# Interleaving the PEER query products and key scores with the expert weighing on the Tensor engine, with a matching reorder on the Scalar engine

A Trainium2 kernel in raw Bass, reviewed for correctness before it was run.

## The reference

~~~python
import jax, jax.numpy as jnp
from jax import lax
import numpy as np
D_MODEL = 1024
BATCH = 1
SEQ = 256
DEPTH = 1
D_FF = 2816
PLE_DIM = 256
HG_HEADS = 4
HG_KDIM = 128
HG_VDIM = 128
HG_FDIM = HG_HEADS * HG_KDIM
HG_WIDTH = HG_HEADS * HG_VDIM
CHUNK = 64
MLA_HEADS = 4
Q_LORA = 256
KV_LORA = 128
NOPE_DIM = 128
ROPE_DIM = 64
V_DIM = 128
QK_DIM = NOPE_DIM + ROPE_DIM
MLA_WIDTH = MLA_HEADS * V_DIM
QBLOCK = 128
ROPE_THETA = 10000.0
MIX_WIDTH = HG_WIDTH + MLA_WIDTH
IN_SIZES = (HG_FDIM, HG_FDIM, HG_WIDTH, HG_WIDTH, Q_LORA, KV_LORA, ROPE_DIM)
IN_WIDTH = sum(IN_SIZES)
EPS = 1e-6
def rms_norm(x, g):
    xf = x.astype(jnp.float32)
    y = xf * lax.rsqrt(jnp.mean(xf * xf, axis=-1, keepdims=True) + EPS)
    return (y * g.astype(jnp.float32)).astype(x.dtype)
def swiglu(x, w_gate, w_up, w_down):
    return (jax.nn.silu(x @ w_gate) * (x @ w_up)) @ w_down
def apply_rope(x, cos, sin):
    x1, x2 = jnp.split(x.astype(jnp.float32), 2, axis=-1)
    return jnp.concatenate([x1 * cos - x2 * sin, x2 * cos + x1 * sin], axis=-1).astype(x.dtype)
def hgrn2_chunkwise(q, log_f, k, v):
    B, S, H, DK = q.shape
    DV = v.shape[-1]
    n_chunks = S // CHUNK
    def to_chunks(t):
        return t.reshape(B, n_chunks, CHUNK, H, t.shape[-1]).transpose(1, 0, 3, 2, 4)
    causal = jnp.tril(jnp.ones((CHUNK, CHUNK), dtype=bool))[:, :, None]
    def step(state, inp):
        q_c, g_c, k_c, v_c = inp
        b = jnp.cumsum(g_c, axis=2)
        diff = b[:, :, :, None, :] - b[:, :, None, :, :]
        decay = jnp.exp(jnp.where(causal, diff, -jnp.inf))
        scores = jnp.einsum('bhtd,bhsd,bhtsd->bhts', q_c, k_c, decay)
        o = (jnp.einsum('bhts,bhsv->bhtv', scores, v_c)
             + jnp.einsum('bhtd,bhdv->bhtv', q_c * jnp.exp(b), state))
        b_last = b[:, :, -1:, :]
        state = (state * jnp.exp(b_last)[:, :, 0, :, None]
                 + jnp.einsum('bhsd,bhsv->bhdv', k_c * jnp.exp(b_last - b), v_c))
        return state, o
    s0 = jnp.zeros((B, H, DK, DV), jnp.float32)
    _, o = lax.scan(step, s0, tuple(map(to_chunks, (q, log_f, k, v))))
    return o.transpose(1, 0, 3, 2, 4).reshape(B, S, H, DV)
def causal_block_attention(q, k, v):
    S = q.shape[2]
    scale = QK_DIM ** -0.5
    outs = []
    for j in range(S // QBLOCK):
        lo, hi = j * QBLOCK, (j + 1) * QBLOCK
        s = jnp.einsum('bhqd,bhkd->bhqk', q[:, :, lo:hi], k[:, :, :hi]).astype(jnp.float32) * scale
        mask = (lo + jnp.arange(QBLOCK))[:, None] >= jnp.arange(hi)[None, :]
        s = jnp.where(mask, s, -jnp.inf)
        pr = jax.nn.softmax(s, axis=-1).astype(v.dtype)
        outs.append(jnp.einsum('bhqk,bhkv->bhqv', pr, v[:, :, :hi]))
    return jnp.concatenate(outs, axis=2)
def first_inputs(seed: int = 0) -> dict:
    key = jax.random.key(seed)
    ks = jax.random.split(key, 24)
    def w(k, shape, fan_in):
        return jax.random.normal(k, shape, jnp.float32) * fan_in ** -0.5
    def gain(k, shape):
        return 1.0 + 0.02 * jax.random.normal(k, shape, jnp.float32)
    offsets = jax.random.randint(ks[2], (BATCH, 1), 0, 1024, dtype=jnp.int32)
    positions = offsets + jnp.arange(SEQ, dtype=jnp.int32)[None, :]
    return {
        "x": jax.random.normal(ks[0], (BATCH, SEQ, D_MODEL), jnp.float32),
        "p": jax.random.normal(ks[1], (DEPTH, BATCH, SEQ, PLE_DIM), jnp.float32),
        "positions": positions,
        "ln_ffn1": gain(ks[3], (DEPTH, D_MODEL)),
        "w1_gate": w(ks[4], (DEPTH, D_MODEL, D_FF), D_MODEL),
        "w1_up": w(ks[5], (DEPTH, D_MODEL, D_FF), D_MODEL),
        "w1_down": w(ks[6], (DEPTH, D_FF, D_MODEL), D_FF),
        "ln_mix": gain(ks[7], (DEPTH, D_MODEL)),
        "w_in": w(ks[8], (DEPTH, D_MODEL, IN_WIDTH), D_MODEL),
        "hg_lb_logits": 0.5 * jax.random.normal(ks[9], (DEPTH + 1, HG_FDIM), jnp.float32),
        "hg_out_norm": gain(ks[10], (DEPTH, HG_HEADS, HG_VDIM)),
        "q_a_norm": gain(ks[11], (DEPTH, Q_LORA)),
        "w_q_up": w(ks[12], (DEPTH, Q_LORA, MLA_HEADS * QK_DIM), Q_LORA),
        "kv_a_norm": gain(ks[13], (DEPTH, KV_LORA)),
        "w_kv_up": w(ks[14], (DEPTH, KV_LORA, MLA_HEADS * (NOPE_DIM + V_DIM)), KV_LORA),
        "w_out": w(ks[15], (DEPTH, MIX_WIDTH, D_MODEL), MIX_WIDTH),
        "ln_ffn2": gain(ks[16], (DEPTH, D_MODEL)),
        "w2_gate": w(ks[17], (DEPTH, D_MODEL, D_FF), D_MODEL),
        "w2_up": w(ks[18], (DEPTH, D_MODEL, D_FF), D_MODEL),
        "w2_down": w(ks[19], (DEPTH, D_FF, D_MODEL), D_FF),
        "ln_ple": gain(ks[20], (DEPTH, D_MODEL)),
        "w_ple_gate": w(ks[21], (DEPTH, D_MODEL, D_MODEL), D_MODEL),
        "w_ple_proj": w(ks[22], (DEPTH, PLE_DIM, D_MODEL), PLE_DIM),
        "ln_final": gain(ks[23], (D_MODEL,)),
    }
def first_block(x, p, positions, ln_ffn1, w1_gate, w1_up, w1_down, ln_mix, w_in,
              hg_lb_logits, hg_out_norm, q_a_norm, w_q_up, kv_a_norm, w_kv_up, w_out,
              ln_ffn2, w2_gate, w2_up, w2_down, ln_ple, w_ple_gate, w_ple_proj, ln_final):
    B, S, _ = x.shape
    split_at = [int(v) for v in np.cumsum(IN_SIZES)[:-1]]
    lower_bounds = jnp.cumsum(jax.nn.softmax(hg_lb_logits.astype(jnp.float32), axis=0), axis=0)
    half = ROPE_DIM // 2
    inv_freq = ROPE_THETA ** (-jnp.arange(half, dtype=jnp.float32) / half)
    ang = positions.astype(jnp.float32)[..., None] * inv_freq
    cos, sin = jnp.cos(ang), jnp.sin(ang)
    h = x
    for i in range(DEPTH):
        h = h + 0.5 * swiglu(rms_norm(h, ln_ffn1[i]), w1_gate[i], w1_up[i], w1_down[i])
        u = rms_norm(h, ln_mix[i]) @ w_in[i]
        hq, hf, hi_, hg, cq, ckv, kr = jnp.split(u, split_at, axis=-1)
        lb = lower_bounds[i]
        f_raw = hf.astype(jnp.float32)
        log_f = jnp.log(lb + (1.0 - lb) * jax.nn.sigmoid(f_raw))
        k_in = (1.0 - lb) * jax.nn.sigmoid(-f_raw)
        o_hg = hgrn2_chunkwise(
            hq.astype(jnp.float32).reshape(B, S, HG_HEADS, HG_KDIM),
            log_f.reshape(B, S, HG_HEADS, HG_KDIM),
            k_in.reshape(B, S, HG_HEADS, HG_KDIM),
            hi_.astype(jnp.float32).reshape(B, S, HG_HEADS, HG_VDIM)).astype(h.dtype)
        o_hg = rms_norm(o_hg, hg_out_norm[i]).reshape(B, S, HG_WIDTH) * jax.nn.silu(hg)
        q = (rms_norm(cq, q_a_norm[i]) @ w_q_up[i]).reshape(B, S, MLA_HEADS, QK_DIM)
        q_nope, q_rope = jnp.split(q, [NOPE_DIM], axis=-1)
        q_rope = apply_rope(q_rope, cos[:, :, None, :], sin[:, :, None, :])
        kv = (rms_norm(ckv, kv_a_norm[i]) @ w_kv_up[i]).reshape(B, S, MLA_HEADS, NOPE_DIM + V_DIM)
        k_nope, v = jnp.split(kv, [NOPE_DIM], axis=-1)
        k_rope = apply_rope(kr, cos, sin)
        k_rope = jnp.broadcast_to(k_rope[:, :, None, :], (B, S, MLA_HEADS, ROPE_DIM))
        qf = jnp.concatenate([q_nope, q_rope], axis=-1).transpose(0, 2, 1, 3)
        kf = jnp.concatenate([k_nope, k_rope], axis=-1).transpose(0, 2, 1, 3)
        o_mla = causal_block_attention(qf, kf, v.transpose(0, 2, 1, 3))
        o_mla = o_mla.transpose(0, 2, 1, 3).reshape(B, S, MLA_WIDTH)
        h = h + jnp.concatenate([o_hg, o_mla], axis=-1) @ w_out[i]
        h = h + 0.5 * swiglu(rms_norm(h, ln_ffn2[i]), w2_gate[i], w2_up[i], w2_down[i])
        gate = jax.nn.sigmoid(rms_norm(h, ln_ple[i]) @ w_ple_gate[i])
        h = h + gate * (p[i].astype(h.dtype) @ w_ple_proj[i])
    return rms_norm(h, ln_final)
POOL_GROUPS = 4
POOL_WINDOWS = (2, 4, 8, 16)
POOL_GROUP_W = 128
POOL_W = POOL_GROUPS * POOL_GROUP_W
POOL_OUT_GROUP_W = D_MODEL // POOL_GROUPS
ATTN_HEADS = 16
HEAD_DIM = 64
ATTN_W = ATTN_HEADS * HEAD_DIM
Q_BLOCK = 128
N_BRANCH = 2
IN_W = POOL_W + 3 * ATTN_W + ATTN_HEADS + N_BRANCH * D_MODEL
PEER_HEADS = 8
N_KEYS = 128
N_EXPERTS = N_KEYS * N_KEYS
PEER_HALF = 128
PEER_KEY_DIM = 2 * PEER_HALF
PEER_TOPK = 16
TOK_CHUNK = 128
N_MOD = 6
NEG_INF = -1e30
def rmsnorm(x, g):
    xf = x.astype(jnp.float32)
    y = xf * lax.rsqrt(jnp.mean(xf * xf, axis=-1, keepdims=True) + EPS)
    return (y * g.astype(jnp.float32)).astype(x.dtype)
def modulate(h, shift, scale):
    return h * (1.0 + scale[:, None, :]) + shift[:, None, :]
def causal_pool_mixer(u, w_pool, pool_scale):
    B, S, _ = u.shape
    ug = u.reshape(B, S, POOL_GROUPS, POOL_GROUP_W)
    cs = jnp.cumsum(ug.astype(jnp.float32), axis=1)
    pos = jnp.arange(S)
    means = []
    for g, w in enumerate(POOL_WINDOWS):
        csg = cs[:, :, g]
        lag = jnp.pad(csg, ((0, 0), (w, 0), (0, 0)))[:, :S]
        cnt = jnp.minimum(pos + 1, w).astype(jnp.float32)[None, :, None]
        means.append((csg - lag) / cnt)
    pooled = jnp.stack(means, axis=2).astype(u.dtype) - ug
    y = jnp.einsum('bsgc,gcd->bsgd', pooled, w_pool).reshape(B, S, D_MODEL)
    return y * pool_scale
def forgetting_attention(q, k, v, log_f):
    B, S, H, Dh = q.shape
    F = jnp.transpose(jnp.cumsum(log_f.astype(jnp.float32), axis=1), (0, 2, 1))
    scale = Dh ** -0.5
    outs = []
    for i in range(S // Q_BLOCK):
        q0 = i * Q_BLOCK
        L = q0 + Q_BLOCK
        s = jnp.einsum('bqhd,bkhd->bhqk', q[:, q0:L], k[:, :L],
                       preferred_element_type=jnp.float32) * scale
        s = s + F[:, :, q0:L, None] - F[:, :, None, :L]
        qpos = q0 + jnp.arange(Q_BLOCK)
        kpos = jnp.arange(L)
        s = jnp.where(kpos[None, :] <= qpos[:, None], s, NEG_INF)
        p = jax.nn.softmax(s, axis=-1).astype(v.dtype)
        outs.append(jnp.einsum('bhqk,bkhd->bqhd', p, v[:, :L]))
    return jnp.concatenate(outs, axis=1).reshape(B, S, H * Dh)
def peer_ffn(h, w_query, sub_keys, expert_u, expert_v):
    B, S, D = h.shape
    q = jnp.einsum('bsd,dk->bsk', h, w_query).reshape(B, S, PEER_HEADS, 2, PEER_HALF)
    sc = jnp.einsum('bshpc,hpnc->bshpn', q, sub_keys,
                    preferred_element_type=jnp.float32)
    s1, i1 = lax.top_k(sc[..., 0, :], PEER_TOPK)
    s2, i2 = lax.top_k(sc[..., 1, :], PEER_TOPK)
    cand_s = (s1[..., :, None] + s2[..., None, :]).reshape(B, S, PEER_HEADS, PEER_TOPK * PEER_TOPK)
    cand_i = (i1[..., :, None] * N_KEYS + i2[..., None, :]).reshape(B, S, PEER_HEADS, PEER_TOPK * PEER_TOPK)
    top_s, sel = lax.top_k(cand_s, PEER_TOPK)
    idx = jnp.take_along_axis(cand_i, sel, axis=-1)
    gates = jax.nn.softmax(top_s, axis=-1).astype(h.dtype)
    T = B * S
    n_chunks = T // TOK_CHUNK
    hc = h.reshape(n_chunks, TOK_CHUNK, D)
    ic = idx.reshape(n_chunks, TOK_CHUNK, PEER_HEADS, PEER_TOPK)
    gc = gates.reshape(n_chunks, TOK_CHUNK, PEER_HEADS, PEER_TOPK)
    def chunk(args):
        xc, ec, wc = args
        u = expert_u[ec]
        a = jax.nn.gelu(jnp.einsum('cd,chkd->chk', xc, u), approximate=False) * wc
        return jnp.einsum('chk,chkd->cd', a, expert_v[ec])
    out = lax.map(chunk, (hc, ic, gc))
    return out.reshape(B, S, D)
def second_inputs(seed: int = 0) -> dict:
    key = jax.random.key(seed)
    ks = jax.random.split(key, 20)
    nrm = jax.random.normal
    d = D_MODEL
    x = nrm(ks[0], (BATCH, SEQ, d), jnp.float32)
    c = nrm(ks[1], (BATCH, d), jnp.float32)
    w_mod = nrm(ks[2], (DEPTH, d, N_MOD * d), jnp.float32) * (0.5 * d ** -0.5)
    b_mod = nrm(ks[3], (DEPTH, N_MOD * d), jnp.float32) * 0.02
    norm1_g = 1.0 + 0.02 * nrm(ks[4], (DEPTH, d), jnp.float32)
    w_in = nrm(ks[5], (DEPTH, d, IN_W), jnp.float32) * d ** -0.5
    b_f = jax.random.uniform(ks[6], (DEPTH, ATTN_HEADS), jnp.float32, 1.0, 4.0)
    w_pool = nrm(ks[7], (DEPTH, POOL_GROUPS, POOL_GROUP_W, POOL_OUT_GROUP_W), jnp.float32) * POOL_GROUP_W ** -0.5
    pool_scale = 1.0 + 0.02 * nrm(ks[8], (DEPTH, d), jnp.float32)
    w_out = nrm(ks[9], (DEPTH, d, d), jnp.float32) * d ** -0.5
    norm2_g = 1.0 + 0.02 * nrm(ks[10], (DEPTH, d), jnp.float32)
    peer_w_query = nrm(ks[11], (DEPTH, d, PEER_HEADS * PEER_KEY_DIM), jnp.float32) * d ** -0.5
    peer_sub_keys = nrm(ks[12], (DEPTH, PEER_HEADS, 2, N_KEYS, PEER_HALF), jnp.float32) * PEER_HALF ** -0.5
    peer_u = nrm(ks[13], (DEPTH, N_EXPERTS, d), jnp.float32) * d ** -0.5
    peer_v = nrm(ks[14], (DEPTH, N_EXPERTS, d), jnp.float32) * PEER_HEADS ** -0.5
    final_g = 1.0 + 0.02 * nrm(ks[15], (d,), jnp.float32)
    return {"x": x, "c": c, "w_mod": w_mod, "b_mod": b_mod, "norm1_g": norm1_g,
            "w_in": w_in, "b_f": b_f, "w_pool": w_pool, "pool_scale": pool_scale,
            "w_out": w_out, "norm2_g": norm2_g, "peer_w_query": peer_w_query,
            "peer_sub_keys": peer_sub_keys, "peer_u": peer_u, "peer_v": peer_v,
            "final_g": final_g}
def second_block(x, c, w_mod, b_mod, norm1_g, w_in, b_f, w_pool, pool_scale, w_out,
              norm2_g, peer_w_query, peer_sub_keys, peer_u, peer_v, final_g):
    B, S, D = x.shape
    for l in range(DEPTH):
        mod = jnp.einsum('bd,de->be', c, w_mod[l]) + b_mod[l]
        sh1, sc1, gt1, sh2, sc2, gt2 = jnp.split(mod, N_MOD, axis=-1)
        h = modulate(rmsnorm(x, norm1_g[l]), sh1, sc1)
        z = jnp.einsum('bsd,de->bse', h, w_in[l])
        o = 0
        u_pool = z[..., o:o + POOL_W]; o += POOL_W
        q = z[..., o:o + ATTN_W].reshape(B, S, ATTN_HEADS, HEAD_DIM); o += ATTN_W
        k = z[..., o:o + ATTN_W].reshape(B, S, ATTN_HEADS, HEAD_DIM); o += ATTN_W
        v = z[..., o:o + ATTN_W].reshape(B, S, ATTN_HEADS, HEAD_DIM); o += ATTN_W
        f_logit = z[..., o:o + ATTN_HEADS]; o += ATTN_HEADS
        g_a = jax.nn.sigmoid(z[..., o:o + D]); o += D
        g_b = jax.nn.sigmoid(z[..., o:o + D])
        y_a = causal_pool_mixer(u_pool, w_pool[l], pool_scale[l])
        log_f = jax.nn.log_sigmoid((f_logit + b_f[l]).astype(jnp.float32))
        y_b = forgetting_attention(q, k, v, log_f)
        y = g_a * y_a + g_b * y_b
        x = x + gt1[:, None, :] * jnp.einsum('bsd,de->bse', y, w_out[l])
        h2 = modulate(rmsnorm(x, norm2_g[l]), sh2, sc2)
        x = x + gt2[:, None, :] * peer_ffn(h2, peer_w_query[l], peer_sub_keys[l], peer_u[l], peer_v[l])
    return rmsnorm(x, final_g)
def setup_inputs(seed=0):
    out = dict(first_inputs(seed))
    for name, value in second_inputs(seed + 1).items():
        if name != "x":
            out[name + "_2"] = value
    return out
def reference(
    x, p, positions, ln_ffn1, w1_gate, w1_up, w1_down, ln_mix, w_in, hg_lb_logits, hg_out_norm,
    q_a_norm, w_q_up, kv_a_norm, w_kv_up, w_out, ln_ffn2, w2_gate, w2_up, w2_down, ln_ple,
    w_ple_gate, w_ple_proj, ln_final, c_2, w_mod_2, b_mod_2, norm1_g_2, w_in_2, b_f_2, w_pool_2,
    pool_scale_2, w_out_2, norm2_g_2, peer_w_query_2, peer_sub_keys_2, peer_u_2, peer_v_2,
    final_g_2,
):
    x = first_block(
        x, p, positions, ln_ffn1, w1_gate, w1_up, w1_down, ln_mix, w_in, hg_lb_logits,
        hg_out_norm, q_a_norm, w_q_up, kv_a_norm, w_kv_up, w_out, ln_ffn2, w2_gate, w2_up,
        w2_down, ln_ple, w_ple_gate, w_ple_proj, ln_final,
    )
    return second_block(
        x, c_2, w_mod_2, b_mod_2, norm1_g_2, w_in_2, b_f_2, w_pool_2, pool_scale_2, w_out_2,
        norm2_g_2, peer_w_query_2, peer_sub_keys_2, peer_u_2, peer_v_2, final_g_2,
    )
_drawn_inputs = setup_inputs
def setup_inputs(seed=0):
    import zlib
    import numpy as np
    out = dict(_drawn_inputs(seed))
    spreads = {}
    factors = {'ln_ffn1': 4.16,
     'ln_mix': 2.889,
     'hg_out_norm': 4.942,
     'q_a_norm': 8.0,
     'kv_a_norm': 7.815,
     'ln_ffn2': 5.098,
     'ln_ple': 64.0,
     'norm1_g_2': 4.739,
     'pool_scale_2': 6.008,
     'norm2_g_2': 31.832,
     'final_g_2': 7.905}
    for name, (base, spread) in spreads.items():
        noise = np.random.default_rng([zlib.crc32(name.encode()), seed]).standard_normal(out[name].shape)
        drawn = base * np.exp(spread * noise) if base else spread * noise
        out[name] = __import__('jax').numpy.asarray(drawn.astype(out[name].dtype))
    for name, factor in factors.items():
        out[name] = (out[name] * factor).astype(out[name].dtype)
    return out
~~~

## The kernel before

This version passed the check below.

Parts that the change does not touch are left out, as marked.

~~~python
from contextlib import ExitStack
import numpy as np
import concourse.bass as bass
from concourse import mybir
P = 128
T = 256
TB = T // P
D = 1024
C = D // P
FF = 2816
FC = FF // P
FB = FF // T
HH = 4
ROPE = 64
QK = 128 + ROPE
AH = 16
AD = 64
PH = 8
NK = 128
TK = 16
EPS = 1e-6
SLOT = C * T
TILE = SLOT // 2
RAW = 2
TILES = 4
BANKS = 4
MODS = 6 * D // T
MOD_RING = 2
NEG = -3.0e38
LEVELS = 7
SLOTS = 16
GROUP = 4
GROUPS = TK // GROUP
FEW = 4
DIAGS = 8
UNITS = PH * TB
ARENA = 18608
AHEAD = 2
F32 = mybir.dt.float32
F32R = mybir.dt.float32r
I32 = mybir.dt.int32
U32 = mybir.dt.uint32
ALU = mybir.AluOpType
ACT = mybir.ActivationFunctionType
AX = mybir.AxisListType.X
S_FFN1 = 0
S_DOWN1 = S_FFN1 + 2 * FB
S_IN = S_DOWN1 + C
N_IN = 10
S_OUT = S_IN + N_IN
S_FFN2 = S_OUT + 4
S_DOWN2 = S_FFN2 + 2 * FB
S_PLE = S_DOWN2 + C
S_IN2 = S_PLE + 4
N_IN2 = 22
S_OUT2 = S_IN2 + N_IN2
S_PQ = S_OUT2 + 4
S_END = S_PQ + PH
DOWN_SLOTS = C * FC // (2 * C)
def weight_slot(n):
    return n + (DOWN_SLOTS - C) * ((n >= S_IN) + (n >= S_PLE))
W_END = weight_slot(S_END)
def tiles_after(n):
    for first in (S_DOWN1, S_DOWN2):
        if first <= n < first + C:
            return 2 * weight_slot(first) + -(-FC * (n - first + 1) // C)
    return 2 * weight_slot(n) + 2
def on_vector(tile):
    n = tile // 2
    if weight_slot(S_IN2 + 2) <= n < weight_slot(S_OUT2 + 2):
        return True
    busy = any(weight_slot(lo) <= n < weight_slot(hi) for lo, hi in ((S_IN + 2, S_OUT + 2), (S_OUT2 + 2, S_PQ)))
    busy = busy or n in (weight_slot(S_DOWN1) + 2, weight_slot(S_DOWN2) + 2)
    return tile % 2 == 0 and not busy
def low_part(tile):
    mine = on_vector(tile)
    return "low_dve" if mine else "low_pool", sum(on_vector(t) == mine for t in range(tile + 1))
def pick_groups(j):
    sizes = [GROUP] * GROUPS if j < UNITS - 1 else [GROUP, 2, 2, 2, 2, 1, 1, 1, 1]
    return [(q, sum(sizes[:q]), size) for q, size in enumerate(sizes)]
def tensor_order():
    def weighs(first, upto):
        return [("weigh", g) for g in range(first, upto)]
    def queries(first, upto):
        return [("query", hd) for hd in range(first, upto)]
    return queries(0, PH) + weighs(0, UNITS * TK)
def query_home(hd):
    return 6 + hd if hd < RAW else hd - RAW
def row_homes():
    homes = [(buffer, None) for buffer in range(PH, SLOTS)]
    for step, n in tensor_order():
        homes.append((query_home(n), ("queried", n + 2)) if step == "query" else (homes[n][0], ("weighed", n + 1)))
    return homes[:UNITS * TK]
HOMES = row_homes()
LOOPED = 1
assert all(HOMES[g][0] == HOMES[g - TK][0] for g in range((LOOPED + 1) * TK, UNITS * TK))
def rows_landed(g):
    buffer = HOMES[g][0]
    return f"landed_rows{buffer}", 16 * sum(b == buffer for b, _ in HOMES[:g + 1])
def columns(widths):
    at, out = 0, {}
    for name, width in widths:
        out[name] = (at, at + width)
        at += width
    return out, at
VEC, N_VEC = columns([("ffn1", C), ("mix", C), ("ffn2", C), ("ple", C), ("final1", C), ("norm1", C),
                      ("norm2", C), ("pool_scale", C), ("hg_norm", HH), ("q_a", 2), ("kv_a", 1),
                      ("lb", 2 * HH), ("c", C), ("b_mod", 6 * C), ("b_f", 1)])
CON, N_CON = columns([("ident", P), ("swap", ROPE), ("causal", 2 * P), ("iota", TK), ("inv_freq", 1),
                      ("is_value", 1), ("not_value", 1), ("sel_q", AH), ("sel_k", AH)])
SMALL, N_SMALL = columns([("w_q_up", 2 * HH * QK), ("w_kv_up", HH * 2 * P), ("w_ple", 2 * D),
                          ("w_pool", 4 * T)])
class Chain:
    def __init__(self, eng, sem, apart):
        self.eng, self.sem, self.waited, self.n, self.turn = eng, sem, apart, 0, 0
    def __call__(self, ins, apart=False):
        self.n += 1
        ins.then_inc(self.sem, 1)
        self.eng.wait_ge(self.sem, self.turn + self.n)
        if apart:
            self.apart()
    def apart(self):
        self.eng.sem_inc(self.waited, 1)
    def loop(self, i, per):
        self.turn, self.start, self.per = i * per, self.n, per
    def end(self, turns):
        assert self.n - self.start == self.per, (self.n - self.start, self.per)
        self.n, self.turn = self.start + turns * self.per, 0
def program(nc, a, out):
    with ExitStack() as ctx:
        sems = {}
        def S(name):
            if name not in sems:
                sems[name] = ctx.enter_context(nc.semaphore(name))
            return sems[name]
        def sb(name, shape, dt=F32):
            return ctx.enter_context(nc.sbuf_tensor(name, shape, dt))
        ps = ctx.enter_context(nc.psum_tensor("ps", [P, 8, 512], F32))
        ring = sb("ring", [P, RAW, SLOT])
        vec = sb("vec", [P, N_VEC])
        con = sb("con", [P, N_CON])
        small = sb("small", [P, N_SMALL])
        keys = sb("keys", [P, 2 * PH, P])
        with nc.sbuf_tensor("rows_l", [P, 2 * D], F32) as rows_l:
            pass
        lev_mask = sb("lev_mask", [P, LEVELS + 1, P], I32)
        inv_count = sb("inv_count", [P, 4, T])
        h = sb("h", [P, C, T])
        sq = sb("sq", [P, C, T])
        ones = sb("ones", [P, P])
        zeros = sb("zeros", [P, P])
        pT = sb("pT", [P, 2, T])
        eps = sb("eps", [P, 2])
        mod = sb("mod", [P, 6 * C])
        coef = sb("coef", [P, 4 * C])
# ... lines 156 to 158 left out
        with nc.sbuf_tensor("rows_s", [P, 2 * D], F32) as rows_s:
# ... lines 160 to 165 left out
        with nc.sbuf_tensor("rows_w", [P, 4, 2 * D], F32) as rows_w:
# ... lines 167 to 169 left out
        with nc.sbuf_tensor("rows_x", [P, 2, 2 * D], F32) as rows_x:
# ... lines 171 to 173 left out
        with nc.sbuf_tensor("arena", [P, ARENA], F32) as arena:
# ... lines 175 to 234 left out
        h2 = e["h2"].rearrange("p (b n) -> p b n", b=TB)
        gtrow, fgrow = small[:, PH * 512:PH * 512 + D], e["qT"]
        gtb = inv_count[:, :, :].rearrange("p g t -> p (g t)").rearrange("p (c t) -> p c t", c=C)
        rows_a = heads(e["rows"], 6)
        out_rows = h[:, :, :].rearrange("p c t -> p (c t)").rearrange("p (b n) -> p b n", b=TB)
        scores = small[:, 0:PH * 512].rearrange("p (h b n) -> p h b n", h=PH, b=TB)
        squares = scores[:, 0:4, 0, :]
        def pair(r):
# ... lines 243 to 275 left out
        def _(sp):
# ... lines 277 to 293 left out
            def load_later(i):
# ... lines 295 to 299 left out
                if i == 3:
                    sp.dma_start(inv_count[:, :, :].rearrange("p g t -> p (g t)"),
                                 a["inv_count"].partition_broadcast(P).rearrange("p a t -> p (a t)")
                                 ).then_inc(S("small_landed"), 16)
                if i == 5:
# ... lines 305 to 346 left out
            for hd in range(RAW):
                load(weight_slot(S_PQ + hd))
            for hd in range(2 * RAW, PH):
                load_query(hd)
            sp.wait_ge(S("out_ready"), 1)
# ... lines 352 to 356 left out
        def _(pe):
# ... lines 358 to 366 left out
            def features(n, turn=0, split_at=None, between=None, halves=(0, 1)):
                r = bank(n, turn)
                for t in halves:
# ... lines 370 to 372 left out
                    for k in range(C):
                        if split_at is not None and t == 0:
                            pe.wait_ge(S("high_x"), split_at * C + k + 1)
                        mm(to, hi[:, k, :], nh[:, k, :], start=(k == 0), stop=False)
                        mm(to, lo[:, k, :], nh[:, k, :], start=False, stop=False)
                    for k in range(C):
                        if split_at is not None and t == 0:
                            pe.wait_ge(S("low_x"), split_at * C + k + 1)
                        last = mm(to, hi[:, k, :], nl[:, k, :], start=False, stop=(k == C - 1))
                    last.then_inc(S("tiles_done"), 1)
                    if between and t == 0:
                        between()
            def tokens(n):
# ... lines 386 to 417 left out
            def square_sum(m, c):
                pe.wait_ge(S("squared"), m * C + c + 1)
                if c == 0 and m:
                    pe.wait_ge(S("std_ready"), m)
                last = sums_of_tokens(4, sq, c)
# ... lines 423 to 430 left out
            def swiglu(n, mod, blocks_before, m, split_at):
# ... lines 432 to 443 left out
                for j in range(C):
                    r = bank(first + j)
                    to = ps[:, r, 0:T]
                    for k in range(FC):
                        if j == 0 and (k == 0 or k == FC - 2):
                            pe.wait_ge(S("low_gu"), blocks_before + FB - (k == 0))
                        at = j * FC + k
# ... lines 451 to 689 left out
            for base, step in ((S_IN2, features), (S_IN2 + 4, features), (S_IN2 + 8, tokens)):
                for j in range(4):
                    if base == S_IN2 and j == 0:
                        step(base, split_at=5)
                    else:
                        step(base + j)
                    if base == S_IN2 and j == 1:
                        plain_spread()
                        forget()
# ... lines 699 to 779 left out
            def first_scores(b):
                pe.wait_ge(S("queries_copied"), b + 1)
                for p in range(2):
                    last = mm(ps[:, 6 + b, p * P:(p + 1) * P], qT[:, p, b * P:(b + 1) * P], keys[:, p, :],
                              start=True, stop=True)
                last.then_inc(S("key_scores"), 1)
            def first_query():
                w = query_weights(0)
                for b in range(TB):
                    cols = slice(b * P, (b + 1) * P)
                    for k in range(C):
                        if b == 0:
                            pe.wait_ge(S("shifted"), C + k + 1)
                        for t in range(2):
                            last = mm(ps[:, first_banks[b], t * P:(t + 1) * P], w[t][:, k, :], sq[:, k, cols],
                                      start=False, stop=(k == C - 1), skip_group_check=True)
                        if b == 1 and k == 1:
                            first_scores(0)
                    last.then_inc(S("queried"), 1)
            def query(hd, between):
                w = query_weights(hd)
                r = bank(S_PQ + hd)
                for t in range(2):
                    for k in range(C):
                        last = mm(pair(r)[:, t, :], w[t][:, k, :], sq[:, k, :], start=(k == 0), stop=(k == C - 1))
                    if t == 0:
                        between()
                last.then_inc(S("queried"), 1)
            def key_scores(hd):
                r = (S_PQ + hd) % BANKS
                pe.wait_ge(S("queries_copied"), hd + 2)
                for b in range(TB):
                    for p in range(2):
                        last = mm(ps[:, r, (2 * b + p) * P:(2 * b + p + 1) * P], qT[:, hd % 2 * 2 + p, b * P:(b + 1) * P],
                                  keys[:, 2 * hd + p, :], start=True, stop=True)
                last.then_inc(S("key_scores"), 1)
            turned = 0
            def turn_around(src, n):
                nonlocal turned
                if turned == 0:
                    pe.wait_ge(S("first_copied"), 1)
                elif turned == 1:
                    pe.wait_ge(S("banks_freed"), S_PQ + 1)
                else:
                    pe.wait_ge(S("turned_copied"), turned - 1)
                b, half = n // 2, n % 2
                for c in range(4):
                    last = nc.tensor.transpose(ps[:, 6 + turned % 2, c * P:(c + 1) * P],
                                               src[:, half * 4 + c, b * P:(b + 1) * P], ident)
                last.then_inc(S("turned"), 1)
                turned += 1
            def turn_residual():
                pe.wait_ge(S("banks_freed"), S_END)
                for b in range(TB):
                    for c in range(C):
                        last = nc.tensor.transpose(ps[:, 2 * b + c // 4, (c % 4) * P:(c % 4 + 1) * P],
                                                   h[:, c, b * P:(b + 1) * P], ident)
                last.then_inc(S("residual_turned"), 1)
            def weigh(acc, j, k, rows, first=False):
                pe.wait_ge(S("diagonals"), j * TK + (k + 1))
                half = mm(ps[:, acc, :], diagonal(k), rows[:, D:D + 512], start=first, stop=False,
                          skip_group_check=True)
                if k == TK - 1:
                    half.then_inc(S("half_weighed"), 1)
                mm(ps[:, acc + 1, :], diagonal(k), rows[:, D + 512:2 * D], start=first, stop=False,
                   skip_group_check=True).then_inc(S("weighed"), 1)
            def weigh_unit(acc, j, opens=False):
                for k in range(TK):
                    weigh(acc, j, k, expert_rows(LOOPED * TK + k), opens and k == 0)
            assert TK % SLOTS == 0 and TK % DIAGS == 0
            first_query()
            for step, n in tensor_order():
                if step == "weigh" and n < LOOPED * TK:
                    weigh(4, n // TK, n % TK, expert_rows(n), n == 0)
                    if n == 3:
                        key_scores(PH - 1)
                if step == "query" and n == 1:
                    query(1, lambda: first_scores(1))
                    for part in range(2):
                        turn_around(sq, part)
                    pe.wait_ge(S("gate_columns"), 1)
                    for part in range(2):
                        turn_around(gtb, part)
                if step == "query" and n >= 2:
                    query(n, lambda: key_scores(n - 1))
                    if n == 2:
                        for part in range(2, 4):
                            turn_around(sq, part)
            turn_residual()
            pe.wait_ge(S("turned_copied"), 6)
            with pe.Fori(LOOPED, PH) as j:
                weigh_unit(4, j)
            weigh_unit(6, PH, opens=True)
            with pe.Fori(PH + 1, 2 * PH) as j:
                weigh_unit(6, j)
        @block.scalar
        def _(act):
            fn = nc.scalar.activation
            own = Chain(act, S("act_own"), S("act_waited"))
            act.dma_start(vec[:, :], a["vec"]).then_inc(S("vec_landed"), 16)
            act.dma_start(con[:, :], a["con"]).then_inc(S("con_landed"), 16)
            act.dma_start(posi[:, :], a["pos"].partition_broadcast(ROPE).rearrange("p a t -> p (a t)")
                          ).then_inc(S("pos_landed"), 16)
            def square(m, c):
                if m == 0:
                    act.wait_ge(S(f"x_landed{c // (C // 2)}"), 16)
                else:
                    n = {1: S_DOWN1, 2: S_OUT, 3: S_DOWN2, 4: S_PLE, 5: S_OUT2}[m] + (c if m in (1, 3) else c // 2)
                    product(n)
                    act.wait_ge(S("banks_freed"), n + 1)
                if m:
                    act.wait_ge(S("sum_ready"), m)
                scale = coef[:, 3 * C + c:3 * C + c + 1] if m == 4 else 1.0
                fn(sq[:, c, :], h[:, c, :], ACT.Square, scale=scale).then_inc(S("squared"), 1)
            def plain_square(c):
                fn(ga[:, c, :], h[:, c, :], ACT.Square).then_inc(S("plain_squared"), 1)
            def load_root():
                fn(std[:, 1, 4:5], eps[:, 0:1], ACT.Sqrt)
            def root(m):
                act.wait_ge(S("sum_ready"), m + 1)
                fn(std[:, 0, 0:TB], ps[:, 4, 0:T:P], ACT.Sqrt, bias=eps[:, 1:2] if m == 4 else eps[:, 0:1], scale=1.0 / D
                   ).then_inc(S("std_ready"), 1)
            def shift(k, first):
                for c in range(C if k == 0 else 0):
                    act.wait_ge(S("scaled"), c + 1)
                    fn(nh[:, c, :], sq[:, c, :], ACT.Identity, bias=mod[:, first + c:first + c + 1]
                       ).then_inc(S("high_x"), 1)
                if k == 0:
                    act.wait_ge(S("low_x"), 6 * C)
                for c in range(C):
                    act.wait_ge(S("scaled"), k * C + c + 1)
                    fn(sq[:, c, :], sq[:, c, :], ACT.Identity, bias=mod[:, first + c:first + c + 1]
                       ).then_inc(S("shifted"), 1)
            def high(tile, turn=0):
                slot = tile // 2
                if tile % 2 == 0:
                    act.wait_ge(S(f"landed{slot % RAW}"), turn * (16 // RAW) + 16 * (slot // RAW + 1))
                if tile >= TILES:
                    act.wait_ge(S("tiles_done"), turn * 2 + (tile - TILES + 1))
                at = (tile % 2) * TILE
                fn(whi[:, tile % TILES, :], ring[:, slot % RAW, at:at + TILE], ACT.Copy).then_inc(S("high_w"), 1)
            tile = 0
            def highs(n, turn=0):
                nonlocal tile
                while tile < min(n, 2 * weight_slot(S_PQ)):
# ... lines 925 to 951 left out
            def gate(n, b, before, turn=0):
                product(n, turn)
                if not (isinstance(b, int) and b + before == 0):
                    act.wait_ge(S("low_gu"), b + before)
                fn(silu[:, :, :], pair(n % BANKS), ACT.Silu).then_inc(S("silu_ready"), 1)
# ... lines 957 to 1088 left out
            for dst, base in ((qp, S_IN2), (kp, S_IN2 + 4)):
                for j in range(4):
# ... lines 1091 to 1093 left out
                    copied(base + j, fn(dst[AD:P, 4 * j + 1:4 * j + 4:2, :], src[AD:P, :, :], ACT.Copy))
                    if base == S_IN2 and j == 2:
                        act.wait_ge(S("decay_abs"), 1)
                        own(fn(fl[0:96, 1, :], fl[0:96, 1, :], ACT.Exp))
# ... lines 1098 to 1149 left out
                nonlocal turned
                act.wait_ge(S("turned"), turned + 1)
                fn(to, ps[:, 6 + turned % 2, :], ACT.Copy).then_inc(S("turned_copied"), 1)
                turned += 1
            def first_out(b):
                act.wait_ge(S("queried"), b + 1)
                fn(qT[:, 0:2, b * P:(b + 1) * P], heads(ps[:, (S_PQ % BANKS, 5)[b], 0:T], 2), ACT.Copy
                   ).then_inc(S("queries_copied"), 1)
                act.wait_ge(S("key_scores"), b + 1)
                fn(scores[:, 0, b, :], ps[:, 6 + b, 0:T], ACT.Copy).then_inc(S(("first_copied", "banks_freed")[b]), 1)
            def query_out(hd):
                act.wait_ge(S("queried"), hd + 2)
                if hd >= 2:
                    act.wait_ge(S("key_scores"), hd)
                fn(qT[:, hd % 2 * 2:hd % 2 * 2 + 2, :], pair((S_PQ + hd) % BANKS), ACT.Copy
                   ).then_inc(S("queries_copied"), 1)
            def scores_out(hd):
                act.wait_ge(S("key_scores"), hd + 2)
                fn(scores[:, hd, :, :].rearrange("p b n -> p (b n)"), ps[:, (S_PQ + hd) % BANKS, :], ACT.Copy
                   ).then_inc(S("banks_freed"), 1)
            def activate(j, q, first, size):
                u = unit(j)
                act.wait_ge(S("dotted"), j * TK + first + size)
                fn(u["act"][:, first:first + size], u["dots"][:, first:first + size], ACT.Gelu
                   ).then_inc(S("gelu_ready"), 1)
                act.wait_ge(S("weights"), j * GROUPS + q + 1)
                for k in range(first, first + size):
                    g = j * TK + k
                    if g >= DIAGS:
                        act.wait_ge(S("weighed"), g - DIAGS + 1)
                    fn(diagonal(g), ident, ACT.Copy, scale=u["w"][:, k:k + 1]).then_inc(S("diagonals"), 1)
            def finish(b):
                if b == 1:
                    fn(lb[:, 7, 3:4], eps[:, 0:1], ACT.Sqrt)
                for x in range(2):
                    at = slice(x * 512, (x + 1) * 512)
                    act.wait_ge(S("summed"), 2 * b + x + 1)
                    fn(squares[:, 2 * x:2 * x + 2, :], out_rows[:, b, at].rearrange("p (k n) -> p k n", k=2), ACT.Square,
                       accum_out=lb[:, 4 + b, x:x + 1]
                       ).then_inc(S("squares_summed"), 1)
                act.wait_ge(S("squares_summed"), 2 * b + 2)
                act.wait_ge(S("first_half"), b + 1)
                fn(lb[:, 6 + b, 0:1], lb[:, 4 + b, 1:2], ACT.Sqrt, bias=lb[:, 6 + b, 2:3], scale=1.0 / D
                   ).then_inc(S("last_std"), 1)
            act.wait_ge(S("banks_freed"), S_PQ)
            first_out(0)
            first_out(1)
            query_out(1)
            for n in range(2):
                turned_out(h2[:, 0, n * 512:(n + 1) * 512])
            for n in range(2):
                turned_out(gtrow[:, n * 512:(n + 1) * 512])
            scores_out(1)
            gate_exp(0)
            query_out(2)
            for n in range(2):
                turned_out(h2[:, 1, n * 512:(n + 1) * 512])
            scores_out(2)
            gate_exp(1)
            fn(lb[:, 7, 3:4], eps[:, 0:1], ACT.Gelu)
            query_out(3)
            scores_out(3)
            query_out(4)
            activate(0, 0, 0, GROUP)
            scores_out(4)
            query_out(5)
            activate(0, 1, GROUP, GROUP)
            scores_out(5)
            query_out(6)
            scores_out(6)
            query_out(7)
            scores_out(7)
            act.dma_start(fgrow, a["final_g"].partition_broadcast(P).rearrange("p a t -> p (a t)")
                          ).then_inc(S("final_landed"), 16)
            for j in range(UNITS):
                for q, first, size in pick_groups(j):
                    if j == 0 and q < 2:
                        continue
                    activate(j, q, first, size)
                if j + AHEAD < UNITS:
                    gate_exp(j + AHEAD)
                if j == PH + 1:
                    finish(0)
            finish(1)
            act.wait_ge(S("inverted"), 1)
            act.wait_ge(S("gained"), 2)
            fn(out_rows[:, 1, 512:D], e["junk"][:, 512:D], ACT.Copy, scale=lb[:, 7, 1:2]).then_inc(S("second_ready"), 1)
            act.wait_ge(S("second_ready"), 1)
            act.dma_start(out[P:T, 512:D], out_rows[:, 1, 512:D]).then_inc(S("stored"), 16)
        @block.vector
        def _(dve):
            v = nc.vector
            own = Chain(dve, S("dve_own"), S("dve_waited"))
            def cols(ap, n):
                return ap.unsqueeze(2).to_broadcast([ap.shape[0], ap.shape[1], n])
            def over(ap, n):
                return ap.unsqueeze(1).to_broadcast([ap.shape[0], n, ap.shape[1]])
            def inverse_std(m):
                dve.wait_ge(S("std_ready"), m + 1)
                v.reciprocal(rinv[:, 0:TB], std[:, 0, 0:TB]).then_inc(S("root_inverted"), 1)
            def scaled(m, gain, to, sem):
                dve.wait_ge(S("spread"), m + 1)
                for c in range(C):
                    v.scalar_tensor_tensor(to[:, c, :], h[:, c, :], gain[:, c:c + 1], ps[:, 4, T:2 * T], ALU.mult,
                                           ALU.mult).then_inc(S(sem), 1)
            def norm(m, gain, to, sem):
                inverse_std(m)
                scaled(m, gain, to, sem)
            tile = 0
            def lows(n, turn=0):
                nonlocal tile
                while tile < min(n, 2 * weight_slot(S_PQ)):
                    if on_vector(tile):
                        low(v, dve, tile, turn).then_inc(S("low_dve"), 1)
                    tile += 1
            def product(n, turn=0):
                lows(tiles_after(n) + TILES, turn)
                dve.wait_ge(S("tiles_done"), turn * 2 + tiles_after(n))
            def low_x(at, x=sq):
                for c in range(C):
                    dve.wait_ge(S("high_x"), at * C + c + 1)
                    v.tensor_tensor(nl[:, c, :], x[:, c, :], nh[:, c, :].bitcast(F32), ALU.subtract
                                    ).then_inc(S("low_x"), 1)
            def low_shifted(at, first):
                for c in range(C):
                    dve.wait_ge(S("high_x"), at * C + c + 1)
                    v.scalar_tensor_tensor(nl[:, c, :], sq[:, c, :], mod[:, first + c:first + c + 1],
                                           nh[:, c, :].bitcast(F32), ALU.add, ALU.subtract).then_inc(S("low_x"), 1)
            dve.wait_ge(S("vec_landed"), 16)
            inverse_std(0)
            low(v, dve, 0).then_inc(S("low_dve"), 1)
            tile = 2
            scaled(0, V("ffn1", 0, C), sq, "normed")
            low_x(0)
            def angles(part):
                if part == 0:
                    rows = V("lb", 0, 2 * HH).rearrange("p (r h) -> p r h", r=2)
                    own(v.tensor_tensor(lb[:, 4, :], rows[:, 0, :], rows[:, 1, :], ALU.max))
                    v.tensor_tensor(lb[:, 0:2, :], rows, over(lb[:, 4, :], 2), ALU.subtract).then_inc(S("lb_shifted"), 1)
                    dve.wait_ge(S("pos_landed"), 16)
# ... lines 1290 to 1350 left out
            def half_residual(slot, mod):
                turns = FB // 2
                for j in range(C):
# ... lines 1354 to 1356 left out
                    if j < 4:
                        weighted(mod + 2 * turns + j // 2, turns + mod // 2, part=j % 2)
                    if mod == 0 and j in (4, 5):
                        angles(j - 4)
                    if mod == 0 and j == 6:
                        bounds()
            half_residual(S_DOWN1, 0)
# ... lines 1364 to 1590 left out
            def choose_keys(j, p):
                head, b = j % PH, j // PH
                if j == 0:
                    dve.wait_ge(S("first_copied"), 1)
# ... lines 1595 to 1598 left out
            def choose_pairs(j):
                u = unit(j)
                own(v.tensor_copy(work[:, 512:544], index))
                own(v.tensor_tensor(cand.rearrange("p (i j) -> p i j", i=TK), cols(u["vals"][:, 0:TK], TK),
                                    over(u["vals"][:, TK:2 * TK], TK), ALU.add))
                top16(cand, u["vals"][:, 32:48], index[:, 0:16], work[:, 256:512])
                v.tensor_scalar(u["less"], u["vals"][:, 32:33], -1.0, None, ALU.mult).then_inc(S("chosen"), 1)
            def choose_experts(j):
                own(v.tensor_scalar(index[:, 16:32], index[:, 0:16], TK - 1, None, ALU.bitwise_and))
                own(v.tensor_scalar(index[:, 0:16], index[:, 0:16], 4, None, ALU.logical_shift_right))
                own(v.tensor_copy(work[:, 544:576], index))
                hot = e["oh"].rearrange("p (k j) -> p k j", j=TK)
                own(v.tensor_tensor(hot, cols(work[:, 544:576], TK), over(iota, 2 * TK), ALU.is_equal))
                hot4 = e["oh"].rearrange("p (s k j) -> p s k j", s=2, j=TK)
                lists = work[:, 512:544].rearrange("p (s j) -> p s j", s=2).unsqueeze(2).to_broadcast([P, 2, TK, TK])
                own(v.tensor_tensor(hot4, hot4, lists, ALU.mult))
                own(v.tensor_reduce(work[:, 576:608], hot, AX, ALU.add))
                if j >= FEW:
                    dve.wait_ge(S("weighed"), (j - FEW + 1) * TK)
                v.scalar_tensor_tensor(unit(j)["index"], work[:, 576:592], float(NK), work[:, 592:608],
                                       ALU.mult, ALU.add).then_inc(S("indices"), 1)
            def choose(j, part):
                if j >= UNITS:
                    return
                if part < 2:
# ... lines 1624 to 1628 left out
            def dots(j, first, size):
                u = unit(j)
                for k in range(first, first + size):
                    g = j * TK + k
                    landed, n = rows_landed(g)
                    dve.wait_ge(S(landed), n)
                    own(v.tensor_tensor_reduce(out=e["junk"], in0=expert_rows(g)[:, 0:D], in1=h2[:, j // PH, :], scale=1.0,
                                               scalar=0.0, op0=ALU.mult, op1=ALU.add, accum_out=u["dots"][:, k:k + 1]))
                    dve.sem_inc(S("dotted"), 1)
# ... lines 1638 to 1645 left out
            def total(b):
                for x in range(2):
                    at = slice(x * 512, (x + 1) * 512)
                    if x == 0:
                        dve.wait_ge(S("half_weighed"), (b + 1) * PH)
                    else:
                        dve.wait_ge(S("weighed"), (b + 1) * PH * TK)
                    own(v.tensor_tensor(e["junk"][:, at], ps[:, 4 + 2 * b + x, :], gtrow[:, at], ALU.mult))
                    own(v.tensor_tensor(out_rows[:, b, at], e["junk"][:, at], ps[:, 2 * b + x, :], ALU.add))
# ... lines 1655 to 1661 left out
            def scaled_first():
                inverse(0)
                v.scalar_tensor_tensor(out_rows[:, 0, :], out_rows[:, 0, :], lb[:, 6, 1:2], fgrow, ALU.mult, ALU.mult
                                       ).then_inc(S("out_ready"), 1)
            def scaled_last():
                for x in range(2):
                    at = slice(x * 512, (x + 1) * 512)
                    own(v.tensor_tensor(e["junk"][:, at], out_rows[:, 1, at], fgrow[:, at], ALU.mult))
                    dve.sem_inc(S("gained"), 1)
                inverse(1)
# ... lines 1672 to 1679 left out
            dve.wait_ge(S("turned_copied"), 2)
            dots(0, 0, GROUP)
            weigh(0, 0, 0, GROUP)
            choose(1, 3)
            dots(0, GROUP, GROUP)
            weigh(0, 1, GROUP, GROUP)
            choose(AHEAD, 0)
            choose(AHEAD, 1)
            for j in range(UNITS):
                if j == PH:
                    dve.wait_ge(S("turned_copied"), 6)
                for q, first, size in pick_groups(j):
                    if j == 0 and q < 2:
                        continue
                    dots(j, first, size)
                    choose(j + AHEAD, q)
                    weigh(j, q, first, size)
                if j == PH + 1:
                    dve.wait_ge(S("turned_copied"), 6)
                    dve.wait_ge(S("residual_turned"), 1)
                    dve.wait_ge(S("final_landed"), 16)
                    total(0)
                if j == PH + 2:
                    scaled_first()
            total(1)
            scaled_last()
        @block.gpsimd
        def _(pool):
# ... lines 1708 to 1757 left out
            def fetch(j, k):
                g = j * TK + k
                if k == 0:
                    pool.wait_ge(S("indices"), j + 1)
                home, freed = HOMES[g]
                if freed:
                    pool.wait_ge(S(freed[0]), freed[1])
                if home == SLOTS - 1 and not freed:
                    pool.wait_ge(S("turned"), 4)
                nc.gpsimd.indirect_dma_start(buffer(home), None, a["expert_uv"],
                                             bass.IndirectOffsetOnAxis(ap=unit(j)["index"][:, k:k + 1], axis=0)
                                             ).then_inc(S(f"landed_rows{home}"), 16)
            for j in range(UNITS):
                for k in range(TK):
                    fetch(j, k)
TURN = (6.28125, 0.0019350051879882812, 3.01991598e-07)
TURN_INV = float(1.0 / (2.0 * np.pi))
HALF_TURN = 3.1415925
ROUND = float(1.5 * 2 ** 23)
def constants():
# ... lines 1778 to 1788 left out
    put("causal", np.concatenate([np.zeros((P, P)), tri], 1))
    put("iota", np.arange(TK)[None, :])
    inv = (10000.0 ** (-np.arange(half, dtype=np.float64) / half)).astype(np.float32)
    put("inv_freq", np.concatenate([inv, inv])[:, None], ROPE)
# ... lines 1793 to 1805 left out
def kernel(**inputs):
# ... lines 1807 to 1846 left out
    arrays = {
# ... lines 1848 to 1852 left out
        "wf": slots(wf, 96)[0].reshape(P, C, 96),
        "keys": x["peer_sub_keys_2"][0].reshape(2 * PH, NK, P).transpose(2, 0, 1),
        "expert_uv": np.concatenate([x["peer_u_2"][0], x["peer_v_2"][0]], 1),
        "final_g": x["final_g_2"].reshape(1, D),
    }
    nc = bacc.Bacc("TRN2", target_bir_lowering=False, num_devices=1)
    feeds, aps = {}, {}
    for name, value in arrays.items():
        value = np.ascontiguousarray(value)
        feeds[f"in_{name}"] = value
        aps[name] = nc.dram_tensor(f"in_{name}", value.shape, mybir.dt.from_np(value.dtype), kind="ExternalInput").ap()
    out = nc.dram_tensor("out", (T, D), F32, kind="ExternalOutput").ap()
# ... lines 1865 to 1868 left out
~~~

## The change

The change starts weighing expert rows before all eight query heads have been computed. Only queries 0 to 2 run up front. Each later head is placed once per sixteen weighing steps, so Tensor work fills the time in which expert rows are fetched and dotted. `tensor_order` defines the schedule and also decides which row buffers are free when. `LOOPED` grows to 5 so that the irregular units are unrolled and the rest stay in a loop, and the Scalar engine drains queries and scores between the activation groups of units 0 to 4.

~~~diff
--- before.py
+++ after.py
@@ -82,18 +82,22 @@
     def weighs(first, upto):
         return [("weigh", g) for g in range(first, upto)]
     def queries(first, upto):
         return [("query", hd) for hd in range(first, upto)]
-    return queries(0, PH) + weighs(0, UNITS * TK)
+    order = queries(0, 3) + weighs(0, GROUP)
+    for hd in range(3, PH):
+        at = (hd - 3) * TK + GROUP
+        order += queries(hd, hd + 1) + weighs(at, at + TK)
+    return order + weighs(at + TK, UNITS * TK)
 def query_home(hd):
     return 6 + hd if hd < RAW else hd - RAW
 def row_homes():
     homes = [(buffer, None) for buffer in range(PH, SLOTS)]
     for step, n in tensor_order():
         homes.append((query_home(n), ("queried", n + 2)) if step == "query" else (homes[n][0], ("weighed", n + 1)))
     return homes[:UNITS * TK]
 HOMES = row_homes()
-LOOPED = 1
+LOOPED = 5
 assert all(HOMES[g][0] == HOMES[g - TK][0] for g in range((LOOPED + 1) * TK, UNITS * TK))
 def rows_landed(g):
     buffer = HOMES[g][0]
     return f"landed_rows{buffer}", 16 * sum(b == buffer for b, _ in HOMES[:g + 1])
@@ -850,19 +854,19 @@
             first_query()
             for step, n in tensor_order():
                 if step == "weigh" and n < LOOPED * TK:
                     weigh(4, n // TK, n % TK, expert_rows(n), n == 0)
-                    if n == 3:
-                        key_scores(PH - 1)
+                    if n % TK == 2 * GROUP - 1:
+                        key_scores(3 + n // TK)
                 if step == "query" and n == 1:
                     query(1, lambda: first_scores(1))
                     for part in range(2):
                         turn_around(sq, part)
                     pe.wait_ge(S("gate_columns"), 1)
                     for part in range(2):
                         turn_around(gtb, part)
                 if step == "query" and n >= 2:
-                    query(n, lambda: key_scores(n - 1))
+                    query(n, lambda: key_scores(n - 1) if n <= 3 else None)
                     if n == 2:
                         for part in range(2, 4):
                             turn_around(sq, part)
             turn_residual()
@@ -1206,27 +1210,18 @@
                 turned_out(h2[:, 1, n * 512:(n + 1) * 512])
             scores_out(2)
             gate_exp(1)
             fn(lb[:, 7, 3:4], eps[:, 0:1], ACT.Gelu)
-            query_out(3)
-            scores_out(3)
-            query_out(4)
-            activate(0, 0, 0, GROUP)
-            scores_out(4)
-            query_out(5)
-            activate(0, 1, GROUP, GROUP)
-            scores_out(5)
-            query_out(6)
-            scores_out(6)
-            query_out(7)
-            scores_out(7)
-            act.dma_start(fgrow, a["final_g"].partition_broadcast(P).rearrange("p a t -> p (a t)")
-                          ).then_inc(S("final_landed"), 16)
             for j in range(UNITS):
                 for q, first, size in pick_groups(j):
-                    if j == 0 and q < 2:
-                        continue
                     activate(j, q, first, size)
+                    if j + 3 < PH and q == 0:
+                        query_out(j + 3)
+                    if j + 3 < PH and q == 1:
+                        scores_out(j + 3)
+                if j + 4 == PH:
+                    act.dma_start(fgrow, a["final_g"].partition_broadcast(P).rearrange("p a t -> p (a t)")
+                                  ).then_inc(S("final_landed"), 16)
                 if j + AHEAD < UNITS:
                     gate_exp(j + AHEAD)
                 if j == PH + 1:
                     finish(0)
~~~

## The check

The check is the build for the chip, then a run in the instruction-level simulator with its race detector on. The run must end, and the outputs must be finite and agree with the reference within bounds. The ways it can end:

A. it passes
B. a data race: two accesses to the same memory (SBUF, PSUM or DRAM) that nothing orders, a PSUM bank conflict among them
C. a semaphore race: a wait that different increments can meet, or an increment or clear that is not ordered with a wait and can change what the wait sees
D. deadlock or hang: instructions wait on each other for ever, whether the build finds the cycle, the simulator stops, or the run times out
E. NaN or inf turns up in an output or on the way
F. wrong values: finite, but they differ from the reference by more than the check allows
G. a read of memory that was never written or still holds another tile's data, or an access out of bounds
H. the build refuses the kernel: no space, an operand or instruction that the hardware rules do not allow, or a check of the builder such as low-precision accumulation
I. the chip stops the program with an error

## The review, before the run

**Buffer homes.** `row_homes` follows the new order.
- Homes 0–7 are buffers 8–15, and 8–10 are 6, 7, 0 (queries 0–2).
- Homes 11–14 are 8–11, freed by `weighed` 1–4, and home 15 is buffer 1.
- Queries 4 to 7 contribute homes 32, 49, 66 and 83.
- From g = 84 the order holds only weighs, so from home 100 on the period is 16. Homes 96–99 are 9, 4, 10, 5, equal to homes 80–83.
- The assertion from (5+1)·16 = 96 therefore holds, and `expert_rows(LOOPED * TK + k)` is right for units 5 and up.

**Weigh coverage.** Steps 0–79 are unrolled, `Fori(LOOPED, PH)` covers units 5–7, and units 8–15 are unchanged. Query 7 stands before weigh 68, inside the unrolled part. Safe.

**Key-score coverage.** `first_scores(0)` and `first_scores(1)` give 1 and 2. `key_scores(1)` sits in query 2 and `key_scores(2)` in query 3. `key_scores(3 + n // TK)` at n = 7, 23, 39, 55, 71 gives heads 3–7. Each head appears once, so the totals are right.

**PSUM banks.**
- Weighing of units 0–7 accumulates in banks 4 and 5. Queries from head 1 use banks 0–3.
- `first_out(1)` reads bank 5 before any `activate`, so the opening weigh cannot overwrite it.
- `turn_residual` still waits `banks_freed` at S_END = 112, reached after `scores_out(7)`.

**`qT` halves.** `query_out(hd)` waits `key_scores` ≥ hd, which means head hd−2 has finished reading. Safe.

**Heads 3–7 on the Scalar engine.** `query_out(j + 3)` follows `activate(j, 0)`, which releases the four weighs after which, for j = 0, query 3 stands. `scores_out(j + 3)` follows `activate(j, 1)`, which supplies diagonals up to 16j + 8. `key_scores(3 + j)` needs exactly those weighs. Consistent.

**Head 2, the place that deserves the least trust.** The lines before the new Scalar loop are unchanged: `query_out(2)`, two `turned_out`, `scores_out(2)`, `gate_exp(1)`, then the loop with `activate(0, 0, ...)`.

`scores_out(2)` begins with `act.wait_ge(S("key_scores"), hd + 2)`, a wait for 4. On the Tensor engine the count stands at 3 after query 2, from `first_scores(0)`, `first_scores(1)` and `key_scores(1)`. The fourth increment is `key_scores(2)`, issued only as the `between` of `query(3, ...)`.

In the new order `queries(0, 3) + weighs(0, GROUP)` puts weighs 0–3 before query 3. Weigh 0 begins with `pe.wait_ge(S("diagonals"), j * TK + (k + 1))`, a wait for 1. The visible increment of `diagonals` is in `activate`, and the first such call is behind `scores_out(2)`.

The cycle is:
- The Scalar engine, at `scores_out(2)`, waits for `key_scores` = 4, which the Tensor engine issues after weighs 0–3.
- The Tensor engine, at weigh 0, waits for `diagonals` = 1, which the Scalar engine issues after `scores_out(2)`.

The Trainium skill's architecture page gives each engine its own instruction stream, synchronised only by semaphores, so neither engine can step past its wait. The Vector engine can dot the first eight rows, which land in free buffers, but that satisfies neither wait. GpSimd then stops at fetch 11, which needs `weighed` 1.

The old order had no such cycle, because query 3 preceded every weigh. Closing it needs `key_scores(2)` before weigh 0, or `scores_out(2)` after `activate(0, 0)` on the Scalar engine.

**Races before that point.** Up to weigh 0 the Tensor order, and fetches 0–10, match the previous version. Nothing new can be flagged earlier. Shapes, dtypes and arithmetic are untouched.

Chances: A 2%, B 2%, C 1%, D 92%, E 0.5%, F 1%, G 0.5%, H 0.5%, I 0.5%.

Forecast: D

## The result

The version deadlocked.

~~~text
DeadlockException: Deadlock detected!
simulate(): machine quiescent with 57 timeline(s) still parked — deadlock:
  core 0 I-12068: parked on SemWait { wait: SyncWait { sync_type: semaphore, id: 173, ant_name: Some("weighed"), wait_mode: sem_ge_imm, wait_value: Some(1), wait_reg: None }, receive_overhead_ns: 8 }
  core 0 I-13154: parked on DeviceAcquire { device: Engine { engine: Activation, component: WAIT_STAGE }, role: OTHER, parts: DeviceParts { mask: 65535, mode: 0 } }
  core 0 I-13229: parked on DeviceAcquire { device: Engine { engine: DVE, component: WAIT_STAGE }, role: OTHER, parts: DeviceParts { mask: 65535, mode: 0 } }
  core 0 I-484: parked on SemWait { wait: SyncWait { sync_type: semaphore, id: 121, ant_name: Some("out_ready"), wait_mode: sem_ge_imm, wait_value: Some(1), wait_reg: None }, receive_overhead_ns: 0 }
  core 0 I-5949: parked on DeviceAcquire { device: Engine { engine: PE, component: WAIT_STAGE }, role: OTHER, parts: DeviceParts { mask: 65535, mode: 0 } }
  core 0 I-5949: parked on SemWait { wait: SyncWait { sync_type: semaphore, id: 172, ant_name: Some("diagonals"), wait_mode: sem_ge_imm, wait_value: Some(1), wait_reg: None }, receive_overhead_ns: 29 }
  core 0 I-5950: parked on DeviceAcquire { device: Engine { engine: PE, component: WAIT_STAGE }, role: OTHER, parts: DeviceParts { mask: 65535, mode: 0 } }
  core 0 I-5952: parked on DeviceAcquire { device: Engine { engine: PE, component: WAIT_STAGE }, role: OTHER, parts: DeviceParts { mask: 65535, mode: 0 } }
  core 0 I-5953: parked on DeviceAcquire { device: Engine { engine: PE, component: WAIT_STAGE }, role: OTHER, parts: DeviceParts { mask: 65535, mode: 0 } }
  core 0 I-5955: parked on DeviceAcquire { device: Engine { engine: PE, component: WAIT_STAGE }, role: OTHER, parts: DeviceParts { mask: 65535, mode: 0 } }
  core 0 I-5956: parked on DeviceAcquire { device: Engine { engine: PE, component: WAIT_STAGE }, role: OTHER, parts: DeviceParts { mask: 65535, mode: 0 } }
  core 0 I-5958: parked on DeviceAcquire { device: Engine { engine: PE, component: WAIT_STAGE }, role: OTHER, parts: DeviceParts { mask: 65535, mode: 0 } }
  core 0 I-5959: parked on DeviceAcquire { device: Engine { engine: PE, component: WAIT_STAGE }, role: OTHER, parts: DeviceParts { mask: 65535, mode: 0 } }
  core 0 I-7762: parked on SemWait { wait: SyncWait { sync_type: semaphore, id: 167, ant_name: Some("key_scores"), wait_mode: sem_ge_imm, wait_value: Some(4), wait_reg: None }, receive_overhead_ns: 8 }
[cut]
~~~

## The repair

A later version passed the same check. Against the failing version:

~~~diff
--- before.py
+++ after.py
@@ -77,23 +77,22 @@
     return "low_dve" if mine else "low_pool", sum(on_vector(t) == mine for t in range(tile + 1))
 def pick_groups(j):
     sizes = [GROUP] * GROUPS if j < UNITS - 1 else [GROUP, 2, 2, 2, 2, 1, 1, 1, 1]
     return [(q, sum(sizes[:q]), size) for q, size in enumerate(sizes)]
 def tensor_order():
     def weighs(first, upto):
         return [("weigh", g) for g in range(first, upto)]
     def queries(first, upto):
         return [("query", hd) for hd in range(first, upto)]
-    order = queries(0, 3) + weighs(0, GROUP)
-    for hd in range(3, PH):
-        at = (hd - 3) * TK + GROUP
-        order += queries(hd, hd + 1) + weighs(at, at + TK)
-    return order + weighs(at + TK, UNITS * TK)
+    order = queries(0, 4) + weighs(0, TK)
+    for hd in range(4, PH):
+        order += queries(hd, hd + 1) + weighs((hd - 3) * TK, (hd - 2) * TK)
+    return order + weighs((PH - 3) * TK, UNITS * TK)
 def query_home(hd):
     return 6 + hd if hd < RAW else hd - RAW
 def row_homes():
     homes = [(buffer, None) for buffer in range(PH, SLOTS)]
     for step, n in tensor_order():
         homes.append((query_home(n), ("queried", n + 2)) if step == "query" else (homes[n][0], ("weighed", n + 1)))
     return homes[:UNITS * TK]
 HOMES = row_homes()
 LOOPED = 5
~~~

## Why

**The lines.** The fault lies in the new `tensor_order`: `order = queries(0, 3) + weighs(0, GROUP)`. It puts weighs 0 to 3 on the Tensor engine before query 3. Query 3 carries the key scores of head 2: `query(n, lambda: key_scores(n - 1) if n <= 3 else None)`. The Scalar engine's lines up to `gate_exp(1)` and the Gelu preload were kept, and they still drain head 2 before the first activation group.

**Code order on the two engines.**
- Tensor: query 2, then weigh 0, then weighs 1 to 3, then query 3 with `key_scores(2)` between its two halves.
- Scalar: `query_out(2)`, two `turned_out`, `scores_out(2)`, `gate_exp(1)`, then `activate(0, 0, ...)`, the first call of the loop.

**The counts.**
- Before weigh 0, `key_scores` has three increments: `first_scores(0)`, `first_scores(1)` and `key_scores(1)`.
- `scores_out(2)` waits for `hd + 2` = 4, so it needs `key_scores(2)`, which stands behind weigh 0 on the Tensor engine.
- Weigh 0 waits for `diagonals` ≥ `j * TK + (k + 1)` = 1. `activate` makes the diagonals, and its first call stands behind `scores_out(2)` on the Scalar engine.

Each engine is held at the earlier of its two places and owes the other an increment from the later one.

**The message.** Both waits appear in it.
- I-5949 is listed at the Tensor engine's wait stage and is parked on `diagonals` ≥ 1, a value that, among the printed waits, only weigh 0 asks for.
- I-7762 is parked on `key_scores` ≥ 4. `query_out(4)` asks for 4 too, but it comes later on the Scalar engine, so this is `scores_out(2)`.
- I-12068 is parked on `weighed` ≥ 1, which fits fetch 11. In the failing order `HOMES[11]` is the buffer freed by weigh 0. The Scalar engine's own wait for that value, at g = 8, is behind its stop, and the Vector engine's visible waits on `weighed` start at 16.
- I-484, on `out_ready`, fits the `sp` stream's wait for the first finished half of the output, which `scaled_first` signals after unit 10.

The last two are consequences of the cycle.

**The repair.** The line that removes the cycle is `order = queries(0, 4) + weighs(0, TK)`, by its `queries(0, 4)`. Query 3 now precedes weigh 0. Its `key_scores(2)` needs `queries_copied` ≥ 4, which `first_out(0)`, `first_out(1)`, `query_out(1)` and `query_out(2)` supply before `scores_out(2)`. The count reaches 4, the Scalar engine passes, and `activate(0, 0, ...)` supplies weigh 0. This is a cure: neither wait of the cycle was dropped or lowered.

The remaining changed lines move queries 4 to 7 from after weighs 19, 35, 51 and 67 to after weighs 15, 31, 47 and 63. They have no part in this cycle. In the failing order query 4 needed 20 diagonals, and `activate(1, 0, ...)` supplies them just before `query_out(4)` waits for that query; heads 5 to 7 repeat the pattern. A smaller change would be `queries(0, 4) + weighs(0, GROUP + TK)`, then the old loop starting at head 4 (not run).

**What is not settled.** The message is cut, and it shows the Vector engine only as waiting to acquire its wait stage, so where that engine stopped is not shown. No run separates the move of query 3 from the moves of queries 4 to 7.

## On a chip

Yes, the chip would hang in the same way: both waits are real semaphore waits in two in-order streams, and nothing else in the printed code supplies either count. This rests on the code and on the Trainium skill's page on debugging hangs, which names an unsatisfiable set of semaphore waits as a usual cause at kernel level; an execution timeout would be the likely sign (not run).

## The review in hindsight

The review was right in letter and cause. The deciding step was to compare the kept Scalar lines with the new Tensor order. It counted `key_scores` at 3 after query 2, found that the fourth increment is "issued only as the `between` of `query(3, ...)`", and noted that the first `diagonals` increment is behind `scores_out(2)`. Both values, 4 and 1, stand in the message, and the `weighed` 1 that it predicted for fetch 11 is there as well.

One side remark goes further than the printed code allows: "The Vector engine can dot the first eight rows". Between `dots(0, 0, GROUP)` and `dots(0, GROUP, GROUP)` stands `weigh(0, 0, 0, GROUP)`, whose body is left out. `activate` raises `gelu_ready` and only then waits for `weights`, so that Vector step probably needs a Gelu result and would stop the engine after four rows. The forecast did not depend on this.

Of its two suggested fixes, the first, `key_scores(2)` before weigh 0, is what the repair does.

## What to carry to other kernels

When work is reordered on one engine, list the waits and increments of every partner engine in its own program order, including the lines that the change keeps, and check each crossing pair, and chains through a third engine, for a cycle. Here the new Scalar loop matched heads 3 to 7, and the cycle lay at head 2, in the kept lines just before the loop. Where a step rides inside another, as `key_scores(n - 1)` does inside `query(n, ...)`, moving the outer step moves the inner increment too, so count that semaphore again at each wait.
